# A change to a kernel

A Trainium2 kernel in raw Bass. Each change is traced through the code before it is run; then its result is given, and at the end why.

## The inputs

From the reference program:

~~~python
D_MODEL = 1024
BATCH = 1
SEQ = 256
DEPTH = 2
D_FF = 2816
NORM_EPS = 1e-6
N_BRANCH = 4
GDN_HEADS = 4
GDN_DK = 64
GDN_DV = 64
GDN_CONV = 4
GDN_CHUNK = 64
S5_GROUPS = 16
S5_GROUP_WIDTH = 16
S5_STATE = 64
S5_WIDTH = S5_GROUPS * S5_GROUP_WIDTH
LRU_WIDTH = 256
LRU_BLOCKS = 4
LRU_BLOCK_WIDTH = LRU_WIDTH // LRU_BLOCKS
LRU_CONV = 4
LRU_C = 8.0
RET_HEADS = 4
RET_DK = 64
RET_DV = 64
RET_CHUNK = 128
ROPE_BASE = 10000.0
BRANCH_WIDTH = 256
IN_SPLITS = (
    GDN_HEADS * (2 * GDN_DK + GDN_DV),
    GDN_HEADS * GDN_DV,
    GDN_HEADS,
    GDN_HEADS,
    S5_WIDTH,
    LRU_WIDTH,
    LRU_WIDTH,
    RET_HEADS * RET_DK,
    RET_HEADS * RET_DK,
    RET_HEADS * RET_DV,
    RET_HEADS * RET_DV,
    N_BRANCH * D_MODEL,
)
N_IN = sum(IN_SPLITS)
kernel_name = "hybrid_gdn_s5_rglru_retnet_macaron"
F32 = jnp.float32
~~~

The reference program's inputs, by name, type and shape:

~~~text
x: float32 [1, 256, 1024]
positions: int32 [1, 256]
ffn1_norm: float32 [2, 1024]
ffn1_w_gate: float32 [2, 1024, 2816]
ffn1_w_up: float32 [2, 1024, 2816]
ffn1_w_down: float32 [2, 2816, 1024]
mix_norm: float32 [2, 1024]
w_in: float32 [2, 1024, 6920]
gdn_conv_w: float32 [2, 4, 768]
gdn_a_log: float32 [2, 4]
gdn_dt_bias: float32 [2, 4]
gdn_norm_w: float32 [2, 64]
s5_lambda_re: float32 [2, 16, 64]
s5_lambda_im: float32 [2, 16, 64]
s5_b_re: float32 [2, 16, 64, 16]
s5_b_im: float32 [2, 16, 64, 16]
s5_c_re: float32 [2, 16, 16, 64]
s5_c_im: float32 [2, 16, 16, 64]
s5_d: float32 [2, 16, 16]
s5_log_dt: float32 [2, 16]
s5_w_glu: float32 [2, 256, 256]
s5_b_glu: float32 [2, 256]
lru_conv_w: float32 [2, 4, 256]
lru_conv_b: float32 [2, 256]
lru_w_a: float32 [2, 4, 64, 64]
lru_b_a: float32 [2, 256]
lru_w_i: float32 [2, 4, 64, 64]
lru_b_i: float32 [2, 256]
lru_lambda: float32 [2, 256]
ret_norm_w: float32 [2, 256]
w_branch: float32 [2, 4, 256, 1024]
w_out: float32 [2, 1024, 1024]
ffn2_norm: float32 [2, 1024]
ffn2_w_gate: float32 [2, 1024, 2816]
ffn2_w_up: float32 [2, 1024, 2816]
ffn2_w_down: float32 [2, 2816, 1024]
final_norm: float32 [1024]
~~~

## The kernel

This version passes the check below. Parts that the changes do not touch are left out, as marked.

~~~python
import math
import numpy as np
import concourse.bass as bass
from concourse import mybir
from contextlib import ExitStack
F32 = mybir.dt.float32
F32R = mybir.dt.float32r
BF16 = mybir.dt.bfloat16
ALU = mybir.AluOpType
ACT = mybir.ActivationFunctionType
P = 128
SEQ, DM, DFF, DEPTH = 256, 1024, 2816, 2
KD = DM // P
MF = DFF // P
# ... lines 15 to 17 left out
NST = 8
# ... lines 19 to 22 left out
LEVELS = 6
# ... lines 24 to 55 left out
PROJ = ["ba", "qkv0", "qkv1", "qkv2", "lx", "ly", "su", "z", "rq", "rk", "rg", "rv"]
SLAB = 53200
DOWN_K = [(0, 8), (8, 15), (15, 22)]
def _pieces():
# ... lines 60 to 62 left out
    def first_two(a, b):
        out.extend((f"{name}.{o}", 8, name if o else None) for o in range(2) for name in (a, b))
    def ffn(f):
        first_two(f"gu{f}_0", f"gu{f}_1")
        for m in range(2, MF):
            pair(f"gu{f}_{m}")
        for j in range(4):
            for o in range(2):
                for n, (a, b) in enumerate(DOWN_K):
                    if j == 3:
                        unit = f"dn{f}_3{'ab'[o]}" if n == 2 else None
                    else:
                        unit = f"dn{f}_{j}" if (o, n) == (1, 2) else None
                    out.append((f"dn{f}_{j}.{3 * o + n}", b - a, unit))
# ... lines 77 to 86 left out
    first_two("wo0", "wo1")
    pair("wo2")
# ... lines 89 to 94 stand in the diff
NP = len(PIECES)
PIECE_INDEX = {name: i for i, (name, _, _) in enumerate(PIECES)}
# ... lines 97 to 107 left out
BLOCKS.update({f"mg{m}.0": (f"mg{4 * b}.0", n) for m, (n, b) in enumerate(MERGE)})
BY_POOL = [i for i, (_n, _, _) in enumerate(PIECES)
# ... lines 110 to 116 stand in the diff
               + [[(f"{n}{hp}_{lv}", "act") for hp in range(2) for n in ("y", "xt")] for lv in range(1, LEVELS - 1)]
               + [[("yt0_5", "act"), ("sc2", "dve"), ("sc3", "dve"), ("y1_5", "act"), ("ro", "act")]])
# ... lines 119 to 128 left out
    layer = 0
class Units:
# ... lines 131 to 136 left out
    def bank(self, name):
        return self.banks[self.at(name) % len(self.banks)]
    def ready(self, name):
        return self.at(name) + 1
    def up_to(self, i):
        return sum(1 for _, _, engine in self.order[:i + 1] if engine == self.order[i][2])
    def previous(self, name):
        i = self.at(name) - len(self.banks)
# ... lines 145 to 151 stand in the diff
        base = -(-nc.sbuf_base // 32) * 32
        ctx.enter_context(nc.sbuf_tensor("slab", [P, SLAB + 8], F32))
        place = {"": 0}
        def sb(name, cols, dt=F32, over=None, skip=0):
# ... lines 156 to 170 left out
        xh = two("xh", KD, dt=F32R)
        wide = sb("wide", 32 * SEQ)[:].rearrange("p (k t) -> p k t", k=32)
        hh = two("hh", MF, dt=F32R, over="wide")
        gates = wide
# ... lines 175 to 177 left out
        qkvp = two("qkvp", 6, SEQ + 3)
        qkv = two("qkv", 6)
        zz, su, ly = two("zz"), two("su"), two("ly")
        lxp = two("lxp", 2, SEQ + 3)
        ret = two("ret", 8)
        rq, rk, rg, rv = (ret[:, 2 * i:2 * i + 2, :] for i in range(4))
        flat8 = two("flat8", 8)
        brh = sb("brh", 8 * SEQ, F32R, over="flat8")[:].rearrange("p (n k t) -> p n k t", n=NB, k=2)
        sb("before_xl", 32)
        xl = two("xl", KD, dt=F32R)
# ... lines 188 to 191 left out
        dec, attn, low, mt = (mats(i) for i in (0, 1, 2, 5))
# ... lines 193 to 195 left out
        lowc = [big[:, c:c + 4 * P].rearrange("p (h t j c) -> p h t j c", h=2, t=2, j=2) for c in (512, 1536, 4096, 4608, 5632, 0)]
# ... lines 197 to 203 left out
        tmpA, tmpB, tmpC, tmpD, tmpE, tmpF = (two("tmp" + c) for c in "ABCDEF")
# ... lines 205 to 208 left out
        invb = two("invb", 1)[:, 0, :]
# ... lines 210 to 213 left out
        squared = flat8
        s5n = lxp[:, :, 3:]
        scanned = (tmpC, tmpD, flat8[:, 0:2, :])
        turned = (tmpE, tmpF, tmpB, flat8[:, 2:4, :])
        go = ly
        scm = [big[:, c:c + 384] for c in (512, 1536, 4096, 4608)]
        psum = [ctx.enter_context(nc.psum_tensor(f"bank{i}", [P, 512], F32)) for i in range(8)]
        main = Units(MAIN, psum[0:3])
        side = Units(SIDE, psum[3:7])
        ybank = psum[7]
        sum_banks = psum[6:8]
# ... lines 225 to 230 left out
        def S(name):
            if name in once:
                return once[name]
            if (Now.layer, name) not in per_layer:
                per_layer[Now.layer, name] = nc.alloc_semaphore(f"{name}_{Now.layer}")
            return per_layer[Now.layer, name]
        def since(name, n):
            return once[name], Now.layer * PER_LAYER[name] + n
        def par_(name, a=0, b=None):
            lo, hi = PCOLS[name]
            return par[:, lo + a:(lo + b if b is not None else hi)]
# ... lines 242 to 248 left out
        def halves(ap, n=2):
            return ap.rearrange("p (k t) -> p k t", k=n)
        def over(ap, n, rows=P):
            return ap.unsqueeze(1).to_broadcast([rows, n, ap.shape[-1]])
        ident, bo = cst_("ident"), cst_("bo")
# ... lines 254 to 256 left out
        for i, n in enumerate(["dt", "lrdt", "th", "mag", "n1", "r1", "r2", "sn", "cs", "ai", "nr", "cre",
                               "cim", "phl", "t1", "t2"]):
            sm[n] = small[:, 8 * i:8 * i + 8]
# ... lines 260 to 265 stand in the diff
        rnh = small[:, 138:140]
        hba, hbi, hbg = small[:, 140:142], small[:, 142:144], small[:, 144:146]
        sp4, ly_, ls_, ls2, lq = (small[:, 146 + 2 * i:148 + 2 * i] for i in range(5))
        parts = [i for i, (_, _, unit) in enumerate(PIECES) if unit is None]
# ... lines 270 to 282 left out
        def piece_at(name):
            return Now.layer * NP + PIECE_INDEX[name]
# ... lines 285 to 303 left out
        merged = [[tmpA, tmpD], [tmpC, tmpE]]
# ... lines 305 to 310 left out
        def r32(ap):
            return ap.bitcast(F32)
# ... lines 313 to 346 left out
        def tensor_layer(pe):
# ... lines 348 to 356 left out
            def main_bank(name):
                if main.previous(name):
                    who, taken = main.previous(name)
                    pe.wait_ge(once[f"main_{who}"], taken)
                return main.bank(name)
# ... lines 362 to 366 left out
            def keep_busy(n, bank=4):
                for _ in range(n):
                    mm(psum[bank][:, 0:P], ident, ident, start=True, stop=True)
            def sum_of_first(which):
# ... lines 371 to 387 stand in the diff
                else:
                    ps = (main_bank(unit) if o == 0 else main.bank(unit))[:, o * SEQ:(o + 1) * SEQ]
                wh, wl = piece(f"{unit}.{o}")
                if unit.startswith("wo"):
                    high, low = mgh, mgl
                else:
                    high, low = xh, xl
# ... lines 395 to 399 left out
            def gate_part(i, o):
                units = [f"g{i - i % 2}", f"g{i - i % 2 + 1}"]
# ... lines 402 to 424 left out
            def late_sums(which):
                sum_of_first(which)
                pe.wait_ge(*since("squares", 5 * which + 5))
# ... lines 428 to 436 stand in the diff
                    pe.wait_ge(once["inv_in"], 1)
# ... lines 438 to 445 stand in the diff
                keep_busy(wait, bank)
                tiles = [piece(f"{u}.0") for u in units]
                for k in range(KD):
                    if k in early:
                        early[k]()
                    pe.wait_ge(*arrived(k))
                    for u, ps, (wh, wl) in zip(units, banks, tiles):
                        last = product(ps[:, 0:SEQ], (wh[:, k, :], wl[:, k, :]), (high[:, k, :], low[:, k, :]), k == 0, k == KD - 1)
                        if k == KD - 1:
                            last.then_inc(S("main" if PIECES[PIECE_INDEX[f"{u}.0"]][2] else "part"), 1)
                for u, at in zip(units, (mid, late)):
                    if len(UNIT_PIECES[u]) > 1:
# ... lines 458 to 466 stand in the diff
                        late_sums(2)
                        Now.layer += 1
                    first_two(units, scaled, 0, early={6: sums_of_last_layer}, mid={2: lambda: late_inverse(1)})
                else:
                    first_two(units, scaled, 0, late={1: column_sums})
                    late_inverse(1)
                for m in range(2, MF):
                    pair(f"gu{f}_{m}")
                for j in range(4):
                    unit = f"dn{f}_{j}"
                    for o in range(2):
                        if j == 3:
                            ps = main_bank(f"{unit}{'ab'[o]}")[:, 0:SEQ]
                        else:
                            ps = (main_bank(unit) if o == 0 else main.bank(unit))[:, o * SEQ:(o + 1) * SEQ]
                        for n, (k0, k1) in enumerate(DOWN_K):
                            if (j, o, n) == (3, 1, 2) and which_after is not None:
                                sum_of_first(which_after)
                            name = f"{unit}.{3 * o + n}"
                            wh, wl = piece(name)
                            for m in range(k0, k1):
                                if j == 0 and o == 0:
                                    pe.wait_ge(*since("hidden", MF * (f - 1) + m + 1))
# ... lines 490 to 505 stand in the diff
            pe.wait_ge(once["tables_load"], TABLE_LOADS)
            pe.wait_ge(S("lru_conv"), 1)
            xc = tmpA
            for unit, wname in (("lr", "wa"), ("li", "wi")):
# ... lines 510 to 527 left out
            ps, tiles = main_bank("rv"), [piece("rv.0"), piece("rv.1")]
# ... lines 529 to 584 left out
            def s5_out(s):
                pe.wait_ge(*since("s5x", s + 1))
                q = 32 * (s % 4)
                o = ybank[q:q + 32, (s // 4) * SEQ:(s // 4 + 1) * SEQ]
                xs = turned[s % 4]
                mm(o, par_("scr", s * 32, s * 32 + 32), xs[:, 0, :], start=True, stop=False, tile_position=(0, q))
                mm(o, par_("sci", s * 32, s * 32 + 32), xs[:, 1, :], start=False, stop=True, tile_position=(0, q)).then_inc(S("s5y"), 1)
            gate(1)
# ... lines 593 to 599 stand in the diff
                pe.wait_ge(S("y_first"), hp + 1)
# ... lines 601 to 613 left out
            def middle(ps, hp, lv, x_unit):
                pe.wait_ge(*since("lowc", 2 * lv + hp + 1))
# ... lines 616 to 633 left out
            def inverse_rows(ps, hp, t_unit):
                pe.wait_ge(S("side_act"), side.taken(t_unit))
                for i in range(4):
                    t, j = i // 2, i % 2
                    for r, out in zip(chunks, others):
# ... lines 639 to 644 stand in the diff
                    for t in range(2):
                        last = mm(ps[:, t * SEQ:(t + 1) * SEQ], cst_("perm"), src[:, t, :], start=True, stop=True)
                    last.then_inc(S("side"), 1)
            def scores(h):
# ... lines 649 to 651 left out
                mm(ps[:, SEQ:384], rk[r, t, P:SEQ], rq[r, t, P:SEQ], start=True, stop=True).then_inc(S("side"), 1)
# ... lines 653 to 805 left out
        def scalar_layer(act):
            A = nc.scalar.activation
            chain = [0]
            def link(ins):
                chain[0] += 1
                ins.then_inc(S("act"), 1)
                act.wait_ge(S("act"), chain[0])
            split = highs
            def split_to(n):
                for i in range(split[0], min(n, DEPTH * NP)):
                    act.wait_ge(once[f"raw{i % RAW_SLOTS}"], 16 * (i // RAW_SLOTS + 1))
                    if i >= SLOTS:
                        act.wait_ge(*piece_used(i - SLOTS))
                    A(slot(whi, i), slot(raw, i), ACT.Copy).then_inc(once["high"], 1)
                split[0] = max(split[0], n)
            def ahead(unit):
                split_to(last_piece(unit) + 3)
            def squares(which):
                name = ("dn1_", "wo", "dn2_")[which]
                for unit, tiles in ((f"{name}0", slice(0, 2)), (f"{name}1", slice(2, 4)), (f"{name}2", slice(4, 6)),
                                    (f"{name}3a", slice(6, 7)), (f"{name}3b", slice(7, 8))):
                    if tiles.start == 6:
                        split_to(last_piece(f"{name}3") + (4 if name == "wo" else 2))
                    else:
                        split_to(last_piece(unit.rstrip("b")) + (4 if tiles.start == 7 else 5))
# ... lines 831 to 838 stand in the diff
                        high_scaled("n1", range(tiles.start, tiles.stop))
                        Now.layer -= 1
                    A(squared[:, tiles, :], x[:, tiles, :], ACT.Square).then_inc(S("squares"), 1)
                    if unit == "dn1_2" and not Now.layer:
                        act.wait_ge(once["remainders"], 1)
                        A(ropes, tmpD[:, 0, :], ACT.Sin)
                        A(ropec, tmpD[:, 1, :], ACT.Sin).then_inc(once["pre_act"], 1)
# ... lines 846 to 860 stand in the diff
                        split_to(last_piece(f"mg{min(KD - 1, MERGE.index((LAST_BRANCH, b)) + 1)}") + 3 + a)
                        act.wait_ge(*since("turned", 2 * b + a + 1))
                        A(of_tokens(mgh, a, b), turned_bank(a, b), ACT.Copy).then_inc(S("sum_high"), 1)
            def stack_masks():
                act.wait_ge(once["tables_load"], TABLE_LOADS)
                A(lev[64:P, :, 0:64], lev[64:P, :, 64:P], ACT.Copy).then_inc(once["masks"], 1)
                A(incl[64:P], chunk_ident[64:P], ACT.Copy).then_inc(once["masks"], 1)
# ... lines 868 to 870 left out
                A(chunk_ident[0:64], ident[0:64, 0:64], ACT.Copy).then_inc(once["masks"], 1)
                A(chunk_ident[64:P], ident[64:P, 64:P], ACT.Copy).then_inc(once["masks"], 1)
            def rms(which):
                act.wait_ge(*since("sums", which + 1))
                for j in range(2):
                    last = A(rms_col[:, j:j + 1], sum_banks[j][:, 0:1], ACT.Sqrt, bias=eps_col, scale=1.0 / DM)
                last.then_inc(S("rms"), 1)
            def copy_inverse(f):
                act.wait_ge(*since("inverse", f))
                A(invb, inv_bank[:, 0:SEQ], ACT.Identity).then_inc(S("inv_copied"), 1)
            def high_hidden(f, m):
                act.wait_ge(S("main_dve"), main.taken(f"gu{f}_{m}"))
# ... lines 883 to 917 left out
            A(ly_, lq, ACT.Exp, scale=-1.0).then_inc(S("pexp"), 1)
# ... lines 919 to 928 left out
            A(sinE, turns_b, ACT.Sin, scale=SIN_SCALE).then_inc(S("tables"), 1)
# ... lines 930 to 932 left out
            split_to(piece_at("dn1_0.5") + 1)
            act.wait_ge(S("tables"), 2)
            A(cosE, turns_b, ACT.Sin, scale=-SIN_SCALE, bias=quarter_col).then_inc(S("tables"), 1)
# ... lines 936 to 947 stand in the diff
            split_to(piece_at("qkv2.0") + 1)
# ... lines 949 to 962 stand in the diff
            A(tmpF[:, 0, :], tmpC[:, 0, :], ACT.Exp)
            for n in range(NCH):
# ... lines 965 to 987 stand in the diff
            A(mx_sq[:, 2:4, :], qkv[:, 2:4, :], ACT.Square, scale=0.5).then_inc(S("qk_sq"), 1)
            ahead("rq")
            for unit, dst, hb in (("lr", tmpB, hba), ("li", tmpD, hbi)):
                act.wait_ge(S("side"), side.ready(unit))
                A(dst[:, 0, :], side.bank(unit)[:, 0:SEQ], ACT.Tanh, scale=0.5, bias=hb[:, 0:1])
                A(dst[:, 1, :], side.bank(unit)[:, SEQ:512], ACT.Tanh, scale=0.5, bias=hb[:, 1:2]).then_inc(S("side_act"), 1)
            act.wait_ge(S("log_a"), 1)
            A(tmpF, tmpC, ACT.Exp, scale=2.0)
# ... lines 996 to 1023 stand in the diff
                gate(i)
            ahead("g0")
            act.wait_ge(S("side"), side.ready("eb"))
            A(egb, halves(side.bank("eb")[:]), ACT.Exp).then_inc(S("side_act"), 1)
            def decayed(hp):
                act.wait_ge(S("side"), side.ready(f"bb{hp}"))
                A(flat(low)[:, hp, :], side.bank(f"bb{hp}")[:, 0:256], ACT.Identity).then_inc(S("side_act"), 1)
# ... lines 1031 to 1038 left out
            A(brh[:, 2], griffin, ACT.Copy).then_inc(S("branch_high"), 1)
            gate_pair(3)
            def out_of(unit, dst, half=0, last=True):
                act.wait_ge(S("side"), side.ready(unit))
# ... lines 1043 to 1082 left out
            def inter(n):
                act.wait_ge(S("side"), side.ready(f"oi{n}"))
                A(go[:, :, 64 * n:64 * n + 64], halves(side.bank(f"oi{n}")[:, 0:P]), ACT.Identity).then_inc(S("side_act"), 1)
# ... lines 1086 to 1088 left out
            act.wait_ge(S("side"), side.ready("rv2"))
            A(tmpC, halves(side.bank("rv2")[:]), ACT.Sqrt, bias=eps_col).then_inc(S("side_act"), 1)
            inter(3)
            ahead("g13")
            act.wait_ge(S("side"), side.ready("glu"))
            A(tmpF[:, 0, :], side.bank("glu")[:, 0:SEQ], ACT.Tanh, scale=0.25, bias=hbg[:, 0:1])
            A(tmpF[:, 1, :], side.bank("glu")[:, SEQ:512], ACT.Tanh, scale=0.25, bias=hbg[:, 1:2]).then_inc(S("side_act"), 1)
            act.wait_ge(S("side_dve"), side.taken("oa1"))
            A(tmpD, go, ACT.Square).then_inc(S("go_sq"), 1)
            act.wait_ge(S("side"), side.ready("gs"))
            A(tmpD, halves(side.bank("gs")[:]), ACT.Sqrt, bias=eps_col).then_inc(S("side_act"), 1)
            act.wait_ge(S("s5_done"), 1)
            A(brh[:, 1], tmpF, ACT.Copy).then_inc(S("branch_high"), 1)
            gate_pair(13)
            ahead("g14")
            gate_pair(15)
            high_merged()
# ... lines 1106 to 1112 stand in the diff
            rms(2)
        def pool_layer(pool):
            tt = nc.gpsimd.tensor_tensor
            def low_parts(names):
# ... lines 1117 to 1126 stand in the diff
            def level_blocks(lv):
                for hp in range(2):
                    pool.wait_ge(S("side_dve"), side.taken(f"qk{hp}" if lv + 1 == LEVELS else f"kk{hp}"))
                    tt(lowc[lv][:, hp].rearrange("p t j c -> p (t j) c"), low[:, hp].rearrange("p t j c -> p (t j) c"),
                       over(lev[:, lv, 0:64], 4), ALU.mult).then_inc(S("lowc"), 1)
            def s5_back(s):
                ss, xs = scanned[s % 3], turned[s % 4]
                pool.wait_ge(*since("s5s", s + 1))
                if s >= 1:
                    pool.wait_ge(*since("s5x", s))
                if s >= 4:
                    pool.wait_ge(*since("s5y", s - 3))
                tt(xs, ss, over(cosE[:, s, :], 2), ALU.mult)
                tt(s5n, ss, over(sinE[:, s, :], 2), ALU.mult).then_inc(S("pool"), 1)
                pool.wait_ge(*since("pool", s + 1))
                tt(xs[:, 0, :], xs[:, 0, :], s5n[:, 1, :], ALU.subtract)
                tt(xs[:, 1, :], xs[:, 1, :], s5n[:, 0, :], ALU.add).then_inc(S("s5x"), 1)
            def add_squares(which):
                for k in range(1, KD - 1):
                    pool.wait_ge(*since("squares", which * 5 + (k // 2 + 1 if k < 6 else 4)))
                    tt(squared[:, 0, :], squared[:, 0, :], squared[:, k, :], ALU.add).then_inc(S("sq_step" if k < KD - 2 else "sq_added"), 1)
                    if k < KD - 2:
                        pool.wait_ge(S("sq_step"), which * (KD - 3) + k)
            if not Now.layer:
                pool.wait_ge(once["squares_in"], 2)
                tt(squared[:, 0:4, :], squared[:, 0:4, :], squared[:, 4:8, :], ALU.add).then_inc(once["squares_added"], 1)
# ... lines 1153 to 1159 stand in the diff
            for hp in range(2):
                pool.wait_ge(*since("lowc", hp + 1))
                tt(mt[:, hp].rearrange("p t j c -> p (t j) c"), over(chunk_ident, 4), lowc[0][:, hp].rearrange("p t j c -> p (t j) c"),
# ... lines 1163 to 1176 left out
        def vector_layer(dve):
            V = nc.vector
            chain = [0]
            def link(ins):
                chain[0] += 1
                ins.then_inc(S("dve"), 1)
                dve.wait_ge(S("dve"), chain[0])
            split = lows
            def split_to(n):
                for i in [i for i in range(split[0], min(n, DEPTH * NP)) if i % NP in BY_DVE]:
                    dve.wait_ge(once["high"], i + 1)
                    V.tensor_tensor(slot(wlo, i), slot(raw, i), r32(slot(whi, i)), ALU.subtract).then_inc(S("low_dve"), 1)
# ... lines 1189 to 1214 stand in the diff
            def hidden(f, m):
                dve.wait_ge(S(f"silu{f}"), m + 1)
                if m >= 2:
                    dve.wait_ge(*since("hidden", MF * (f - 1) + m - 1))
                V.tensor_tensor(tmpC[:, m % 2, :], tmpB[:, m % 2, :], main.bank(f"gu{f}_{m}")[:, SEQ:512], ALU.mult).then_inc(S("main_dve"), 1)
            def up(f, ms):
# ... lines 1221 to 1227 stand in the diff
                        hidden(f, m - 1)
                    if m >= 2:
# ... lines 1230 to 1234 left out
            def down(name, scale, low=None, between=None):
                for j in range(4):
                    if j < 3:
                        split_to(last_piece(f"{name}{j}") + 4)
                    else:
                        split_to(last_piece(f"{name}3") + (3 if name == "wo" else 1))
                    for unit, tiles in ((f"{name}{j}", slice(2 * j, 2 * j + 2)),) if j < 3 else ((f"{name}3a", slice(6, 7)), (f"{name}3b", slice(7, 8))):
                        if tiles.start == 7:
                            split_to(last_piece(f"{name}3") + 4)
                        n = tiles.stop - tiles.start
                        dve.wait_ge(S("main"), main.ready(unit))
                        ps = halves(main.bank(unit)[:, 0:n * SEQ], n)
                        if name == "wo":
                            V.scalar_tensor_tensor(x[:, tiles, :], ps, scale, x[:, tiles, :], ALU.mult, ALU.add).then_inc(S("main_dve"), 1)
                        else:
                            link(V.scalar_tensor_tensor(ps, ps, scale, over(invb, n), ALU.mult, ALU.mult))
                            V.tensor_tensor(x[:, tiles, :], x[:, tiles, :], ps, ALU.add).then_inc(S("main_dve"), 1)
                        if j < 3:
                            split_to(last_piece(unit) + 5)
                        elif tiles.start == 6:
                            split_to(last_piece(f"{name}3") + (4 if name == "wo" else 2))
                        if low:
                            low(range(tiles.start, tiles.stop))
                    if between and j == 1:
                        between()
            def rope_turns():
# ... lines 1261 to 1271 left out
                V.tensor_scalar(r, r, PI_SAFE, -PI_SAFE, ALU.min, ALU.max).then_inc(once["remainders"], 1)
            if not Now.layer:
# ... lines 1274 to 1282 stand in the diff
                V.reciprocal(inv_rms, rms_col).then_inc(once["inv_in"], 1)
                split_to(6)
# ... lines 1285 to 1400 left out
            link(V.scalar_tensor_tensor(ci, ci, -1.0, c2, ALU.mult, ALU.subtract))
            turn_tables(0)
            for m in range(13, MF):
# ... lines 1404 to 1413 stand in the diff
            link(V.tensor_scalar(tmpC[:, 1, :], tmpC[:, 1, :], nega, None, ALU.mult))
            for n in range(NCH):
                c = slice(64 * n, 64 * n + 64)
# ... lines 1417 to 1422 stand in the diff
            V.tensor_copy(rows[32:36, :], tmpC[32:36, 1, :])
# ... lines 1424 to 1433 stand in the diff
                    if k == 1 and t % 2 == 0:
                        dve.wait_ge(S("taps"), t // 2 + 1)
                    last = V.scalar_tensor_tensor(qkv[:, t, :], qkvp[:, t, k:k + SEQ], gw(k, t), qkv[:, t, :], ALU.mult, ALU.add)
                if k < 3:
# ... lines 1438 to 1447 stand in the diff
            for k in range(1, 4):
                for t in range(2):
                    last = V.scalar_tensor_tensor(xc[:, t, :], lxp[:, t, k:k + SEQ], lw(k, t), xc[:, t, :], ALU.mult, ALU.add)
                if k < 3:
# ... lines 1452 to 1460 stand in the diff
            for t in range(2):
                last = V.tensor_scalar(tmpC[:, t, :], tmpB[:, t, :], 1.0, sp4[:, t:t + 1], ALU.add, ALU.mult)
            last.then_inc(S("log_a"), 1)
            dve.wait_ge(S("log_a"), 1)
            link(V.scalar_tensor_tensor(tmpB, tmpD, 1.0, xc, ALU.add, ALU.mult))
# ... lines 1466 to 1477 stand in the diff
            for t in range(2):
                last = V.tensor_tensor_scan(tmpF[:, t, :], tmpC[:, t, :], tmpB[:, t, :], 0.0, ALU.mult, ALU.add)
            link(last)
            def below(hp):
                ps = side.bank(f"gb{hp}")
                dve.wait_ge(S("side"), side.ready(f"gb{hp}"))
# ... lines 1484 to 1496 left out
            V.scalar_tensor_tensor(qkv[:, 2:4, :], qkv[:, 2:4, :], 0.5, mx_sq[:, 2:4, :], ALU.mult, ALU.mult).then_inc(S("k_normed"), 1)
# ... lines 1498 to 1553 left out
                V.tensor_tensor_scan(ss[:, 0, :], mag, tmpA[:, 0, :], 0.0, ALU.mult, ALU.add).then_inc(S("s5s"), 1)
# ... lines 1555 to 1653 left out
            normed = halves(side.bank("gs")[:])
# ... lines 1655 to 1660 left out
            def gated(m, a):
# ... lines 1662 to 1666 left out
                dve.wait_ge(S("main"), main.ready(unit))
                ins = V.scalar_tensor_tensor(out, gates[:, 2 * i:2 * i + 2, :].rearrange("p k t -> p (k t)"), 1.0, bank, ALU.add, ALU.mult)
                if n == FIRST_BRANCH:
                    ins.then_inc(S("main_dve"), 1)
                else:
                    link(ins)
                    V.tensor_tensor(merged_tile(a, b), merged_tile(a, b), bank, ALU.add).then_inc(S("main_dve"), 1)
            def low_merged(a, b):
                dve.wait_ge(*since("sum_high", 2 * b + a + 1))
                V.tensor_tensor(of_tokens(mgl, a, b), turned_bank(a, b), r32(of_tokens(mgh, a, b)), ALU.subtract).then_inc(S("merged"), 1)
            for m in range(KD):
                ahead(f"mg{m}")
                for a in range(2):
                    if m == MERGE.index((LAST_BRANCH, 0)) + 2:
                        low_merged(a, 0)
# ... lines 1682 to 1695 stand in the diff
            inverted(2)
        def tensor_last(pe):
            pe.wait_ge(*since("inv_rms", 3))
# ... lines 1699 to 1737 left out
def _weight_pieces(a, l):
    def tiles(w):
# ... lines 1740 to 1756 left out
    ba = np.zeros((DM, P), np.float32)
# ... lines 1758 to 1760 left out
    pair("ba", tiles(ba))
    for i in range(3):
        pair(f"qkv{i}", tiles(col["qkv"][:, 256 * i:256 * i + 256]))
    for n in ("z", "su", "lx", "ly", "rq", "rk", "rg"):
        pair(n, tiles(col[n]))
    rv = tiles(col["rv"]).transpose(0, 2, 1, 3)
# ... lines 1767 to 1771 left out
    wo = tiles(a["w_out"][l])
# ... lines 1773 to 1778 left out
    this, after = _weight_pieces(a, l), _weight_pieces(a, (l + 1) % DEPTH)
# ... lines 1780 to 1874 left out
~~~

## The check

Each version is built for the chip and then run in the instruction-level simulator with its race detector on. The run must end, and the outputs must be finite and agree with the reference within bounds. A version can fail by a data race, a semaphore race, a deadlock, NaN or inf, wrong values, a read of memory that it has not written, or a refusal by the build. The simulator fills memory that was never written with NaN and refuses most reads of bytes that still belong to an earlier tile.

## Change 1, to the kernel above

~~~diff
--- before.py
+++ after.py
@@ -89,6 +89,7 @@
     out.extend([("wo3.0", 8, "wo3a"), ("wo3.1", 8, "wo3b")])
     ffn(2)
     return out
+NORM_AT = {"n1": 0, "nm": 1, "n2": 2}
 MERGE = [(2, 0), (1, 0), (0, 0), (3, 0), (2, 1), (1, 1), (0, 1), (3, 1)]
 FIRST_BRANCH, LAST_BRANCH = 2, 3
 PIECES = _pieces()
@@ -110,7 +111,7 @@
            if _n.startswith("mg") or _n in [f"g{_k}.1" for _k in range(11, 16)] + ["wo0.0", "wo1.0"]]
 BY_DVE = [i for i in range(len(PIECES)) if i not in BY_POOL]
 MAIN = ([(f"gu1_{m}", "dve") for m in range(MF)] + [(f"dn1_{j}", "dve") for j in ("0", "1", "2", "3a", "3b")]
-        + [("invm", "dve")] + [(n, "act") for n in PROJ] + [(f"g{i}", "act") for i in range(16)]
+        + [(n, "act" if n == "rv" else "dve") for n in PROJ] + [(f"g{i}", "act") for i in range(16)]
         + [(f"mg{m}{ab}", "dve") for m in range(KD) for ab in "ab"] + [(f"wo{i}", "dve") for i in ("0", "1", "2", "3a", "3b")]
         + [(f"gu2_{m}", "dve") for m in range(MF)] + [(f"dn2_{j}", "dve") for j in ("0", "1", "2", "3a", "3b")])
 LEVEL_UNITS = ([[("x0_0", "act"), ("y0_0", "act"), ("x1_0", "act"), ("yt1_0", "act"), ("pq2", "dve"), ("pq3", "dve")]]
@@ -145,7 +146,7 @@
         return (self.order[i][2], self.up_to(i)) if i >= 0 else None
     def taken(self, name):
         return self.up_to(self.at(name))
-PER_LAYER = {"xf": KD - 1, "xh": 3 * KD, "scaled": 2 * KD, "gated": 2 * MF, "inverse": 2, "inv_copied": 2, "hh": 2 * MF, "hidden": 2 * MF, "squares": 15, "sums": 3, "rms": 3, "inv_rms": 3, "normed_dve": KD // 2, "normed_pool": KD // 2, "lowc": 2 * LEVELS, "turned": 4, "sum_high": 4, "merged": 4, "s5s": NST, "s5x": NST, "s5y": NST, "pool": NST}
+PER_LAYER = {"xh": 3 * KD, "scaled": 3 * KD, "gated": 2 * MF, "inverse": 3, "inv_copied": 3, "hh": 2 * MF, "hidden": 2 * MF, "squares": 15, "sums": 3, "rms": 3, "inv_rms": 3, "lowc": 2 * LEVELS, "turned": 4, "sum_high": 4, "merged": 4, "s5s": NST, "s5x": NST, "s5y": NST, "pool": NST}
 def trunk(nc, weights, params, consts, positions, x_in, y_out):
     ctx = ExitStack()
     with ctx:
@@ -260,6 +261,7 @@
         sm["den"], sm["ph"] = sm["dt"], sm["n1"]
         eps_col, scratch, quarter_col = small[:, 134:135], small[:, 133:134], small[:, 132:133]
         rms_col, inv_rms = small[:, 156:158], small[:, 158:160]
+        half_inv = rms_col
         one_col = cst_("one")
         nega = small[:, 135:136]
         gnh = small[:, 136:137]
@@ -371,17 +373,6 @@
                 pe.wait_ge(S("sq_added"), which + 1)
                 for j in range(2):
                     mm(sum_banks[j][:, 0:1], squared[:, 0, j * P:(j + 1) * P], one_col, start=True, stop=False)
-            def sum_of_last(which):
-                keep_busy(4)
-                pe.wait_ge(*since("squares", 5 * which + 5))
-                for j in range(2):
-                    last = mm(sum_banks[j][:, 0:1], squared[:, KD - 1, j * P:(j + 1) * P], one_col, start=False, stop=True)
-                last.then_inc(S("sums"), 1)
-            def inverse_norms(norm):
-                ps = main_bank(f"inv{norm}")
-                for j in range(2):
-                    last = mm(ps[:, j * P:(j + 1) * P], inv_rms[:, j:j + 1].to_broadcast([P, P]), ident, start=True, stop=True)
-                last.then_inc(S("main"), 1)
             def half(unit, o, at={}):
                 if f"{unit}{'ab'[o]}" in main.names:
                     ps = main_bank(f"{unit}{'ab'[o]}")[:, 0:SEQ]
@@ -428,9 +419,9 @@
                 for j in range(2):
                     last = mm(sum_banks[j][:, 0:1], squared[:, KD - 1, j * P:(j + 1) * P], one_col, start=False, stop=True)
                 last.then_inc(S("sums"), 1)
-            def late_inverse(f):
-                if f == 2:
-                    pe.wait_ge(*since("inv_rms", 2))
+            def late_inverse(n):
+                if n > 1:
+                    pe.wait_ge(*since("inv_rms", n - 1))
                 elif Now.layer:
                     pe.wait_ge(*since("inv_rms", 0))
                 else:
@@ -438,8 +429,6 @@
                 for j in range(2):
                     last = mm(inv_bank[:, j * P:(j + 1) * P], inv_rms[:, j:j + 1].to_broadcast([P, P]), ident, start=True, stop=True)
                 last.then_inc(once["inverse"], 1)
-            def norm_tile(k):
-                return since("normed_pool" if k % 2 else "normed_dve", k // 2 + 1)
             def first_two(units, arrived, wait, bank=4, early={}, mid={}, late={}):
                 high, low = (mgh, mgl) if units[0] == "wo0" else (xh, xl)
                 banks = [main_bank(u) for u in units]
@@ -458,9 +447,9 @@
                         half(u, 1, at)
             def ffn(f, which_after):
                 units = [f"gu{f}_0", f"gu{f}_1"]
-                scaled = lambda k: since("scaled", KD * (f - 1) + k + 1)
+                scaled = lambda k: since("scaled", 2 * KD * (f - 1) + k + 1)
                 if f == 2:
-                    first_two(units, scaled, 0, early={6: lambda: late_sums(1)}, mid={2: lambda: late_inverse(2)})
+                    first_two(units, scaled, 0, early={6: lambda: late_sums(1)}, mid={2: lambda: late_inverse(3)})
                 elif Now.layer:
                     def sums_of_last_layer():
                         Now.layer -= 1
@@ -490,16 +479,11 @@
                                 last = product(ps, (wh[:, m - k0, :], wl[:, m - k0, :]), (hh[:, m, :], hl[:, m, :]),
                                                m == 0, m == MF - 1)
                             last.then_inc(S("main" if PIECES[PIECE_INDEX[name]][2] else "part"), 1)
-                if which_after is not None:
-                    sum_of_last(which_after)
             if not Now.layer:
                 pe.wait_ge(once["small_loads"], 16)
                 keep_busy(24)
-            ffn(1, 0)
-            keep_busy(3)
-            pe.wait_ge(*since("inv_rms", 1))
-            inverse_norms("m")
-            first_two(["ba", "qkv0"], norm_tile, 7)
+            ffn(1, None)
+            first_two(["ba", "qkv0"], lambda k: since("scaled", KD + k + 1), 0, early={6: lambda: late_sums(0)}, late={2: lambda: late_inverse(2)})
             for unit in PROJ[2:8]:
                 pair(unit)
             pe.wait_ge(S("par"), 16)
@@ -593,7 +577,7 @@
             against_k("kk", 2)
             against_k("qk", 0)
             gate(2)
-            pe.wait_ge(S("main_act"), main.taken("su"))
+            pe.wait_ge(S("main_dve"), main.taken("su"))
             s5_in((0, 1))
             gate(3)
             def first_pair(hp):
@@ -639,6 +623,7 @@
                         last = mm(ps[r, i * 64:(i + 1) * 64], mt[out, hp, t, j, :], my[out, hp, t, j, :], start=True, stop=True)
                 return last
             def rotated():
+                pe.wait_ge(S("main_dve"), main.taken("rg"))
                 pe.wait_ge(S("main_act"), main.taken("rv"))
                 for unit, src in (("rotq", rq), ("rotk", rk)):
                     ps = side_bank(unit)
@@ -831,8 +816,8 @@
                     if tiles.start == 7:
                         A(scratch, eps_col, ACT.Sqrt)
                     act.wait_ge(S("main_dve"), main.taken(unit))
-                    if which == 1:
-                        high_scaled("n2", range(tiles.start, tiles.stop))
+                    if which < 2:
+                        high_scaled(("nm", "n2")[which], range(tiles.start, tiles.stop))
                     if which == 2 and Now.layer + 1 < DEPTH:
                         Now.layer += 1
                         act.wait_ge(S("par"), 16)
@@ -846,15 +831,6 @@
             def high_scaled(wname, ks):
                 for k in ks:
                     A(xh[:, k, :], x[:, k, :], ACT.Identity, scale=par_(wname, k, k + 1)).then_inc(S("xh"), 1)
-            def high_inputs(norm):
-                for k in range(KD):
-                    if k < KD - 1:
-                        act.wait_ge(*since("xf", k + 1))
-                    else:
-                        act.wait_ge(S("main_dve"), main.taken(f"inv{norm}"))
-                    A(xh[:, k, :], flat8[:, k, :], ACT.Copy).then_inc(S("xh"), 1)
-                    if k % 4 == 3:
-                        split_to(split[0] + 1)
             def high_merged():
                 for b in range(2):
                     for a in range(2):
@@ -936,12 +912,11 @@
             if not Now.layer:
                 stack_masks()
             squares(0)
+            split_to(split[0] + 1)
             rms(0)
-            high_inputs("m")
+            copy_inverse(2)
             split_to(piece_at("qkv1.0") + 1)
-            act.wait_ge(S("main"), main.ready("ba"))
-            A(tmpB[:, 0, :], main.bank("ba")[:, 0:SEQ], ACT.Identity, bias=par_("dtb")).then_inc(S("main_act"), 1)
-            act.wait_ge(S("main_act"), main.taken("ba"))
+            act.wait_ge(S("main_dve"), main.taken("ba"))
             link(A(tmpF[:, 0, :], tmpB[:, 0, :], ACT.Abs))
             split_to(piece_at("qkv1.1") + 1)
             link(A(tmpF[:, 0, :], tmpF[:, 0, :], ACT.Exp, scale=-1.0))
@@ -949,14 +924,12 @@
             A(tmpF[:, 1, :], tmpF[:, 0, :], ACT.Ln, bias=1.0).then_inc(S("ln1p"), 1)
             A(tmpB[:, 1, :], tmpB[:, 0, :], ACT.Tanh, scale=0.5).then_inc(S("ln1p"), 1)
             def first_taps(i):
-                act.wait_ge(S("main_act"), main.taken(f"qkv{i}"))
+                act.wait_ge(S("main_dve"), main.taken(f"qkv{i}"))
                 for t in (2 * i, 2 * i + 1):
                     last = A(qkv[:, t, :], qkvp[:, t, 0:SEQ], ACT.Identity, scale=par_("gconv", t, t + 1))
                 last.then_inc(S("taps"), 1)
             for i in range(3):
                 ahead(f"qkv{i}")
-                act.wait_ge(S("main"), main.ready(f"qkv{i}"))
-                A(qkvp[:, 2 * i:2 * i + 2, 3:], halves(main.bank(f"qkv{i}")[:]), ACT.Identity).then_inc(S("main_act"), 1)
                 if i:
                     first_taps(i - 1)
             act.wait_ge(S("gc"), 1)
@@ -965,23 +938,18 @@
                 c = slice(64 * n, 64 * n + 64)
                 last = A(tmpF[:, 1, c], tmpC[:, 0, c], ACT.Exp, scale=-1.0, bias=tmpC[:, 0, 64 * n + 63:64 * n + 64])
             last.then_inc(S("egc"), 1)
-            def copied(unit, dst):
-                ahead(unit)
-                act.wait_ge(S("main"), main.ready(unit))
-                A(dst, halves(main.bank(unit)[:]), ACT.Identity).then_inc(S("main_act"), 1)
             first_taps(2)
-            copied("lx", lxp[:, :, 3:])
-            act.wait_ge(S("main_act"), main.taken("lx"))
+            ahead("lx")
+            act.wait_ge(S("main_dve"), main.taken("lx"))
             for t in range(2):
                 last = A(tmpA[:, t, :], lxp[:, t, 0:SEQ], ACT.Identity, scale=par_("lconv", t, t + 1), bias=par_("lcb", t, t + 1))
             last.then_inc(S("taps"), 1)
-            copied("ly", ly)
-            copied("su", su)
+            ahead("ly")
+            ahead("su")
             ahead("z")
             act.wait_ge(S("conv"), 1)
             A(qkvp[:, :, 3:], qkv, ACT.Tanh, scale=0.5).then_inc(S("conv_t"), 1)
-            copied("z", zz)
-            act.wait_ge(S("main_act"), main.taken("z"))
+            act.wait_ge(S("main_dve"), main.taken("z"))
             A(tmpE, zz, ACT.Tanh, scale=0.5).then_inc(S("zt"), 1)
             act.wait_ge(S("silu_q"), 1)
             A(mx_sq[:, 0:2, :], qkv[:, 0:2, :], ACT.Square, scale=0.5).then_inc(S("qk_sq"), 1)
@@ -996,28 +964,29 @@
             A(tmpE, tmpC, ACT.Tanh, scale=-1.0).then_inc(S("lru_t"), 1)
             act.wait_ge(S("lru_t"), 1)
             A(tmpC, tmpC, ACT.Exp).then_inc(S("lru_a"), 1)
-            copied("rq", rq)
-            copied("rk", rk)
+            ahead("rk")
             ahead("rg")
             for unit, dst in (("l2q", mx_sq[:, 0:2, :]), ("l2k", mx_sq[:, 2:4, :])):
                 act.wait_ge(S("side"), side.ready(unit))
                 A(dst, halves(side.bank(unit)[:]), ACT.Sqrt, scale=float(DH), bias=eps_col).then_inc(S("side_act"), 1)
             act.wait_ge(S("lru_q"), 1)
             A(tmpE, tmpE, ACT.Sqrt, scale=0.25).then_inc(S("lru_m"), 1)
-            copied("rg", rg)
             ahead("rv")
             act.wait_ge(S("gelu_in"), 1)
             A(tmpD, tmpD, ACT.Tanh, scale=GELU_C).then_inc(S("gelu_t"), 1)
             act.wait_ge(S("side"), side.ready("rowt"))
             A(rowT, halves(side.bank("rowt")[:, 0:SEQ]), ACT.Identity).then_inc(S("side_act"), 1)
-            copied("rv", rv)
+            act.wait_ge(S("main"), main.ready("rv"))
+            for j in range(2):
+                last = A(rv[:, j, :], main.bank("rv")[:, j * SEQ:(j + 1) * SEQ], ACT.Identity, scale=inv_rms[:, j:j + 1])
+            last.then_inc(S("main_act"), 1)
             def gate(i):
                 act.wait_ge(S("main"), main.ready(f"g{i}"))
                 if i == 11:
                     act.wait_ge(*since("s5x", 8))
                 if i == 15:
                     act.wait_ge(S("branch2"), 1)
-                A(gates[:, 2 * i:2 * i + 2, :], halves(main.bank(f"g{i}")[:]), ACT.Tanh, scale=0.5).then_inc(S("main_act"), 1)
+                A(gates[:, 2 * i:2 * i + 2, :], halves(main.bank(f"g{i}")[:]), ACT.Tanh, scale=half_inv[:, i % 2:i % 2 + 1]).then_inc(S("main_act"), 1)
             def gate_pair(i):
                 ahead(f"g{i}")
                 gate(i - 1)
@@ -1106,7 +1075,7 @@
             squares(1)
             split_to(split[0] + 1)
             rms(1)
-            copy_inverse(2)
+            copy_inverse(3)
             silus(2, range(MF))
             squares(2)
             split_to(split[0] + 1)
@@ -1117,10 +1086,6 @@
                 for i in [Now.layer * NP + i for i in BY_POOL if PIECES[i][0].split(".")[0] in names]:
                     pool.wait_ge(once["high"], i + 1)
                     tt(slot(wlo, i), slot(raw, i), r32(slot(whi, i)), ALU.subtract).then_inc(S("low_pool"), 1)
-            def low_inputs():
-                for k in range(1, KD, 2):
-                    pool.wait_ge(*since("xh", KD + k + 1))
-                    tt(xl[:, k, :], flat8[:, k, :], r32(xh[:, k, :]), ALU.subtract).then_inc(S("normed_pool"), 1)
             def low_branch(n, src):
                 pool.wait_ge(S("branch_high"), {2: 1, 1: 2}[n])
                 tt(brl[n], src, r32(brh[:, n]), ALU.subtract).then_inc(S(f"branch{n}"), 1)
@@ -1153,7 +1118,6 @@
                 pool.wait_ge(once["squares_added"], 1)
                 tt(squared[:, 0:2, :], squared[:, 0:2, :], squared[:, 2:4, :], ALU.add).then_inc(once["squares_added"], 1)
             add_squares(0)
-            low_inputs()
             low_parts(PROJ + [f"g{i}" for i in range(4)])
             pool.wait_ge(once["masks"], 4)
             level_blocks(0)
@@ -1189,26 +1153,13 @@
                 split[0] = max(split[0], n)
             def ahead(unit):
                 split_to(last_piece(unit) + 3)
-            def low_scaled(f, wname, ks):
+            def low_scaled(wname, ks):
                 for k in ks:
-                    dve.wait_ge(*since("xh", 2 * KD * (f - 1) + k + 1))
+                    dve.wait_ge(*since("xh", KD * NORM_AT[wname] + k + 1))
                     V.scalar_tensor_tensor(xl[:, k, :], x[:, k, :], par_(wname, k, k + 1), r32(xh[:, k, :]), ALU.mult, ALU.subtract).then_inc(S("scaled"), 1)
-            def low_input(k):
-                if k % 2 == 0:
-                    dve.wait_ge(*since("xh", KD + k + 1))
-                    V.tensor_tensor(xl[:, k, :], flat8[:, k, :], r32(xh[:, k, :]), ALU.subtract).then_inc(S("normed_dve"), 1)
             def inverted(which):
                 dve.wait_ge(*since("rms", which + 1))
                 V.reciprocal(inv_rms, rms_col).then_inc(S("inv_rms"), 1)
-            def normed(norm, wname):
-                dve.wait_ge(S("main"), main.ready(f"inv{norm}"))
-                ps = main.bank(f"inv{norm}")
-                for k in range(KD):
-                    last = V.scalar_tensor_tensor(flat8[:, k, :], x[:, k, :], par_(wname, k, k + 1), ps[:, 0:SEQ], ALU.mult, ALU.mult)
-                    last.then_inc(*((S("xf"), 1) if k < KD - 1 else (S("main_dve"), 1)))
-                    if k >= 2:
-                        low_input(k - 2)
-                low_input(KD - 2)
             def low_hidden(f, m):
                 dve.wait_ge(*since("hh", MF * (f - 1) + m + 1))
                 V.tensor_tensor(hl[:, m, :], tmpC[:, m % 2, :], r32(hh[:, m, :]), ALU.subtract).then_inc(S("hidden"), 1)
@@ -1221,7 +1172,7 @@
                 for m in ms:
                     ahead(f"gu{f}_{m}")
                     if m == 0:
-                        dve.wait_ge(*since("inv_copied", f))
+                        dve.wait_ge(*since("inv_copied", 2 * f - 1))
                     dve.wait_ge(S("main"), main.ready(f"gu{f}_{m}"))
                     V.tensor_tensor(tmpB[:, m % 2, :], main.bank(f"gu{f}_{m}")[:, 0:SEQ], invb, ALU.mult).then_inc(S("gated"), 1)
                     if m:
@@ -1274,9 +1225,9 @@
                 split_to(2)
                 dve.wait_ge(S("norms"), 16)
                 dve.wait_ge(once["x_load"], 16)
-                low_scaled(1, "n1", range(4))
+                low_scaled("n1", range(4))
                 dve.wait_ge(once["x_load2"], 16)
-                low_scaled(1, "n1", range(4, KD))
+                low_scaled("n1", range(4, KD))
                 split_to(5)
                 dve.wait_ge(once["small_loads"], 16)
                 dve.wait_ge(once["rms_in"], 1)
@@ -1404,10 +1355,20 @@
                 up(1, [m])
                 for part in {17: (5, 6), 18: (7,), 19: (8, 9), 20: (10, 11), 21: ()}.get(m, (m - 12,)):
                     turn_tables(part)
-            down("dn1_", 0.5, between=None if Now.layer else rope_turns)
+            down("dn1_", 0.5, low=lambda ks: low_scaled("nm", ks), between=None if Now.layer else rope_turns)
             inverted(0)
-            normed("m", "nm")
+            dve.wait_ge(*since("inv_rms", 1))
+            V.tensor_scalar(half_inv, inv_rms, 0.5, None, ALU.mult)
+            def normed(unit, dst):
+                dve.wait_ge(S("main"), main.ready(unit))
+                V.tensor_tensor(dst, halves(main.bank(unit)[:]), over(invb, 2), ALU.mult).then_inc(S("main_dve"), 1)
+            split_to(piece_at("qkv1.0") + 1)
+            dve.wait_ge(*since("inv_copied", 2))
+            dve.wait_ge(S("main"), main.ready("ba"))
+            link(V.tensor_tensor(tmpB[:, 0, :], main.bank("ba")[:, 0:SEQ], invb, ALU.mult))
+            V.tensor_scalar(tmpB[:, 0, :], tmpB[:, 0, :], par_("dtb"), None, ALU.add).then_inc(S("main_dve"), 1)
             split_to(piece_at("qkv1.1") + 1)
+            normed("qkv0", qkvp[:, 0:2, 3:])
             split_to(piece_at("qkv2.0") + 1)
             dve.wait_ge(S("ln1p"), 1)
             link(V.scalar_tensor_tensor(tmpC[:, 1, :], tmpB[:, 0, :], 0.0, tmpF[:, 1, :], ALU.max, ALU.add))
@@ -1417,6 +1378,7 @@
                 last = V.tensor_tensor_scan(tmpC[:, 0, c], cst_("one").to_broadcast([P, 64]), tmpC[:, 1, c], 0.0, ALU.mult, ALU.add)
             last.then_inc(S("gc"), 1)
             split_to(piece_at("lx.0"))
+            normed("qkv1", qkvp[:, 2:4, 3:])
             dve.wait_ge(S("ln1p"), 2)
             dve.wait_ge(S("gc"), 1)
             link(V.tensor_scalar(tmpC[:, 1, :], tmpB[:, 1, :], 1.0, 0.5, ALU.add, ALU.mult))
@@ -1424,10 +1386,12 @@
             link(V.tensor_copy(rows[64:68, :], tmpC[32:36, 1, :]))
             V.tensor_copy(rows[0:4, :], tmpC[0:4, 0, :])
             ahead("qkv2")
+            normed("qkv2", qkvp[:, 4:6, 3:])
             dve.wait_ge(S("egc"), 1)
             V.tensor_tensor(rows[64:68, :], rows[64:68, :], tmpF[64:68, 0, :], ALU.mult)
             V.tensor_copy(rows[96:100, :], tmpF[96:100, 1, :]).then_inc(S("rows"), 1)
             ahead("lx")
+            normed("lx", lxp[:, :, 3:])
             gw = lambda k, t: par_("gconv", 6 * k + t, 6 * k + t + 1)
             for k in range(1, 4):
                 for t in range(6):
@@ -1438,10 +1402,11 @@
                     link(last)
                 if k == 1:
                     ahead("ly")
+                    normed("ly", ly)
                 if k == 2:
                     ahead("su")
             last.then_inc(S("conv"), 1)
-            ahead("su")
+            normed("su", su)
             xc = tmpA
             dve.wait_ge(S("taps"), 4)
             lw = lambda k, t: par_("lconv", 2 * k + t, 2 * k + t + 1)
@@ -1452,9 +1417,11 @@
                     link(last)
             last.then_inc(S("lru_conv"), 1)
             ahead("z")
+            normed("z", zz)
             dve.wait_ge(S("conv_t"), 1)
             V.scalar_tensor_tensor(qkv, qkvp[:, :, 3:], 1.0, qkv, ALU.add, ALU.mult).then_inc(S("silu_q"), 1)
             ahead("rq")
+            normed("rq", rq)
             dve.wait_ge(S("zt"), 1)
             V.scalar_tensor_tensor(zz, tmpE, 1.0, zz, ALU.add, ALU.mult)
             dve.wait_ge(S("side_act"), side.taken("li"))
@@ -1466,12 +1433,13 @@
             dve.wait_ge(S("lru_t"), 1)
             V.scalar_tensor_tensor(tmpE, tmpF, 1.0, tmpE, ALU.add, ALU.mult).then_inc(S("lru_q"), 1)
             ahead("rk")
-            dve.wait_ge(S("main_act"), main.taken("ly"))
+            normed("rk", rk)
             dve.wait_ge(S("lru_q"), 1)
             link(V.tensor_tensor(tmpD, ly, ly, ALU.mult))
             link(V.tensor_scalar(tmpD, tmpD, 0.044715, 1.0, ALU.mult, ALU.add))
             V.tensor_tensor(tmpD, tmpD, ly, ALU.mult).then_inc(S("gelu_in"), 1)
             ahead("rg")
+            normed("rg", rg)
             dve.wait_ge(S("lru_m"), 1)
             dve.wait_ge(S("lru_a"), 1)
             link(V.tensor_tensor(tmpB, tmpB, tmpE, ALU.mult))
@@ -1682,14 +1650,14 @@
                     gated(m, a)
             low_merged(0, 1)
             low_merged(1, 1)
-            down("wo", 0.5, low=lambda ks: low_scaled(2, "n2", ks))
+            down("wo", 0.5, low=lambda ks: low_scaled("n2", ks))
             split_to(piece_at("gu2_1.1") + 1)
             inverted(1)
             up(2, range(MF))
             def next_scaled(ks):
                 Now.layer += 1
                 dve.wait_ge(S("par"), 16)
-                low_scaled(1, "n1", ks)
+                low_scaled("n1", ks)
                 Now.layer -= 1
             down("dn2_", 0.5, low=next_scaled if Now.layer + 1 < DEPTH else None)
             split_to((Now.layer + 1) * NP + 4)
~~~

### Trace

1. Diff, in order.
 - `NORM_AT` numbers the three norms.
 - `MAIN` loses `invm`; every `PROJ` unit but `rv` is drained by "dve".
 - `PER_LAYER`: `scaled`, `inverse` and `inv_copied` become 3·8, 3, 3; `xf` and `normed_*` go.
 - `half_inv` aliases `rms_col`.
 - Tensor queue: `sum_of_last`, `inverse_norms` and `norm_tile` go; `late_inverse(n)`; `ffn(1, None)`; `ba`/`qkv0` use `late_sums(0)` and `late_inverse(2)`; `s5_in` and `rotated` wait on `main_dve`.
 - Scalar queue: `high_scaled("nm")` in `squares(0)`, one extra split, `copy_inverse(2)`, copies removed, `rv` scaled by `inv_rms`, gates by `half_inv`, last copy index 3.
 - Pool: `low_inputs` goes.
 - Vector queue: `low_scaled` counts, `down("dn1_", low=...)`, `half_inv`, eleven drains multiplied by `invb`.

2. Counts. `xh` per layer runs n1 1..8, nm 9..16, n2 17..24, matching `KD * NORM_AT[wname] + k + 1`. `scaled` has the same order. The `ba` pair waits for `KD + k + 1` = 9..16, `ffn(2)` for `2 * KD * (f - 1) + k + 1` = 17..24, `ffn(1)` for 1..8. `up` waits for `inv_copied` at `2 * f - 1`: 1 for f=1, 3 for f=2; `down` follows `up`. `late_inverse(2)` waits for `inv_rms` 1, `late_inverse(3)` for 2, and layer 1's first for `since("inv_rms", 0)` = 3, layer 0's last. All agree.

3. Does the sum of squares still close? `ffn(1, None)` skips `sum_of_first`; the `early={6: ...}` entry calls `late_sums(0)`, which holds `sum_of_first` and the stop matmuls. It waits for `squares` 5 before waiting for tile 6. Squares come from the scalar queue after `main_dve` reaches `taken(dn1_3b)`, which needs only `dn1_3b`, already issued by the tensor queue. No cycle. The last `ffn(2, ...)` call lies in lines left out; were a `which_after` passed there, its closing sum would now be missing. The printed lines do not show that.

4. Do `inverted(0)` and `qkv0.1` block each other? Let L be the index of `dn1_3`'s last piece; then `ba.0`, `qkv0.0`, `qkv0.1`, `qkv1.0` are L+1..L+4. Taking `last_piece` as L, `squares(0)` splits through L+3 at tile 7, and the added `split_to(split[0] + 1)` makes L+4 before `rms(0)`. The vector queue has lows through L+3 at tile 7, then `inverted(0)`, which needs only the sums at k=6 of the first halves. Its `split_to(piece_at("qkv1.0") + 1)` waits for the high of `qkv1.0`, then makes L+4's low. The scalar queue gives that before `rms(0)`; `copy_inverse(2)`, which comes later, needs `late_inverse(2)` at k=2 of `qkv0.1`. The tensor queue has L+3, `qkv0.1`, by then. The ring closes without a deadlock.

5. Bank recycling over three main banks: with `invm` gone, `ba` follows `dn1_2` and `qkv0` follows `dn1_3a`, both drained. `qkv2` waits for `ba`, `lx` for `qkv0`, `z` for `lx`, `rq` for `ly`, `rv` for `rq`, `g1` for `rg`. The vector drain order is ba, qkv0, qkv1, qkv2, lx, ly, su, z, rq, rk, rg, the order of `PROJ`, so `taken` numbers match their increments.

6. Vector against scalar, by hand. `first_taps(0)` wants `qkv0`, drained before the wait for `ln1p`. `gc` precedes the `qkv1` drain; `first_taps(1)` wants that, then `egc` follows. The vector queue drains `qkv2` before waiting for `egc`. `first_taps(2)` then passes, `ahead("lx")` gives `ly`'s highs, and the vector queue's `ahead("lx")` wants exactly those before it drains `lx`. The scalar queue splits for `ly`, `su` and `z` before waiting for `conv`. `z` is drained before `conv_t` is waited for, and `zt` follows it.

 For the late ones, `normed("rq", rq)` precedes `log_a`. The order of tensor instructions between `li` and `rv` is left out. The removed scalar copies of `rq` and `rk` stood before the `l2q` drain, consistent with those projections preceding it, but an unseen dependency on `log_a` there cannot be excluded.

7. Is `half_inv` a race with `rms_col`? `inverted(0)` reads it; `dve.wait_ge(*since("inv_rms", 1))` holds until that read and the write of `inv_rms` complete, so `V.tensor_scalar(half_inv, ...)` is ordered. Gates read it on the scalar queue after `main_dve` waits of later vector instructions. The Trainium skill calls the VectorE queue strict FIFO but warns that its drain is no visibility fence; here semaphore waits on later instructions separate the accesses. `rms(1)` rewrites the column from the scalar queue after all sixteen gates, with the `main_dve` waits of `squares(1)` in between.

8. `invb` is overwritten by `copy_inverse(2)` after `taken(dn1_3b)`, so `down`'s readers are finished; `copy_inverse(3)` follows the wo adds and therefore the `rg` drain. `inv_rms` is replaced at `inverted(1)`, long after `rv` was scaled.

9. Same-engine reads whose wait went: `ly` is written by the vector queue, then read after the removed `main_act` wait. Between stand `link` waits on later vector instructions and the `lru_q` wait, so completion is covered. `qkvp`, `lxp` and `zz` come back through `taps` and `zt`, whose producers waited for the drains. The two `ba` steps are joined by `link`.

10. Values. `invb` runs along tokens in the free dimension, right for feature-major units. `rv` holds tokens on partitions, and `inv_rms[:, j:j + 1]` picks its half. Gate pairs `g{i - i % 2}` and its successor share their pieces, so `i % 2` reads as the token half, and `half_inv` carries the former 0.5.

11. Operands: each drain has one PSUM input and an SBUF broadcast, legal by the Trainium skill's rule of at most one PSUM tensor input on VectorE; the scalar operands are `[P, 1]`. `normed` is later rebound to a view, after the printed calls.

12. `xh`/`xl` for nm are written from `taken(dn1_0)`, when every `gu1` matmul is complete. `flat8` stays as squares until `late_sums(0)`; later vector writers come after `inv_copied`, which follows those matmuls. `inv_bank` is defined in a line left out; the first printed side use waits for `lru_conv`, behind `inv_copied`.

13. Nothing printed fails. The riskiest new access is the `rms_col` alias, closed by the `inv_rms` wait, with the split order around `qkv0.1` next, closed by the splits through L+3 at tile 7. Residual doubt sits in the unseen last `ffn(2, ...)` call and the unseen waits on moved buffers. The forecast is a pass.

Verdict before the run: it passes the check (chance of passing: 73 in 100).

### Result

The version deadlocked.

~~~text
DeadlockException: Deadlock detected!
simulate(): machine quiescent with 24 timeline(s) still parked — deadlock:
  core 0 I-17201: parked on SemWait { wait: SyncWait { sync_type: semaphore, id: 141, ant_name: Some("inv_rms"), wait_mode: sem_ge_imm, wait_value: Some(6), wait_reg: None }, receive_overhead_ns: 29 }
  core 0 I-17217: parked on SemWait { wait: SyncWait { sync_type: semaphore, id: 96, ant_name: Some("barrier_Pool_Activation_PE_DVE_SP_gather"), wait_mode: sem_ge_imm, wait_value: Some(4), wait_reg: None }, receive_overhead_ns: 8 }
  core 0 I-4078: parked on SemWait { wait: SyncWait { sync_type: semaphore, id: 140, ant_name: Some("rms"), wait_mode: sem_ge_imm, wait_value: Some(6), wait_reg: None }, receive_overhead_ns: 7 }
[cut]
~~~

## Trying a fix

Step 3 found it: `inv_rms` 6 and `rms` 6 are layer 1's third norm (3 + 3), likely a left-out `ffn(2, 2)` without `sum_of_last`, so `rms(2)` starves. The printed message is cut. The repair must restore that closing sum for any non-None `which_after`.

~~~diff
--- before.py
+++ after.py
@@ -374,4 +374,10 @@
                 for j in range(2):
                     mm(sum_banks[j][:, 0:1], squared[:, 0, j * P:(j + 1) * P], one_col, start=True, stop=False)
+            def sum_of_last(which):
+                keep_busy(4)
+                pe.wait_ge(*since("squares", 5 * which + 5))
+                for j in range(2):
+                    last = mm(sum_banks[j][:, 0:1], squared[:, KD - 1, j * P:(j + 1) * P], one_col, start=False, stop=True)
+                last.then_inc(S("sums"), 1)
             def half(unit, o, at={}):
                 if f"{unit}{'ab'[o]}" in main.names:
@@ -480,4 +486,6 @@
                                                m == 0, m == MF - 1)
                             last.then_inc(S("main" if PIECES[PIECE_INDEX[name]][2] else "part"), 1)
+                if which_after is not None:
+                    sum_of_last(which_after)
             if not Now.layer:
                 pe.wait_ge(once["small_loads"], 16)
~~~

`sum_of_last` again closes what `sum_of_first` opens in the last block, so `sums` reaches 6, then `rms` 6 and `inv_rms` 6. `ffn(1, None)` skips it, so `late_sums(0)` still raises `sums` only once. The restored lines stood in the passing kernel with the same waits and banks. The remaining risk is a race or a wrong value that the parked run did not report; the run reached the last norm, which makes that less likely. Chance of passing: 88 in 100.

The patched version passed the check.

The run confirms that the restored closing sum ends the deadlock; the patched version was not run on a chip. The `ffn(2, 2)` of the cause guessed at a left-out call; the pass bears out a `which_after` there, since the restored helper has no other printed caller. Both hunks were tested together. The patch cures the fault and gives up nothing of the change, as `ffn(1, None)` skips the call. The printed lines show no other place to mend.

## Why change 1 failed

The code's rule: a wait needs enough increments. The printed calls leave five on `sums`: three from layer 0's norms, the last through layer 1's `late_sums(2)`, and two from layer 1's own. `rms(2)` wants one more; its own park on `sums` is not among the printed lines of the message, which show the waits on `rms` and `inv_rms` that follow from it. Before the change, the shared tail of `ffn` supplied it. A chip would likely hang too: the Trainium skill on debugging hangs lists unsatisfiable semaphore waits as a cause.

The trace in hindsight. Step 3 met the fault and dropped it with "The printed lines do not show that." The last `ffn(2, ...)` call is out of sight; that no printed line makes the sixth increment of `sums` is not.

Step 2 checked the waits on `xh`, `scaled`, `inv_copied` and `inv_rms`, but never counted `sums`. The printed `late_sums(2)` stands only in the branch that serves the previous layer, while `tensor_last` opens with `pe.wait_ge(*since("inv_rms", 3))`, so the last layer needed another producer.

A second printed sign was the surviving `sum_of_first(which_after)` with `start=True, stop=False`. Its closing matmul with `stop=True` had gone with `sum_of_last`, so either the parameter was dead or a group stayed open.

Step 13's "Nothing printed fails" is therefore false. It named the unseen call as residual doubt and still forecast a pass.

To carry over. When a change removes a helper that increments a semaphore because one of its callers now does that work elsewhere, count that semaphore's increments against every wait on it, through the last layer, and treat a surviving first half of the removed pair as a sign that a caller may still need the second.
